# A change to a kernel

A Trainium2 kernel in raw Bass. Each change is traced through the code before it is run; then its result is given, and at the end why.

## The inputs

From the reference program:

~~~python
D_MODEL = 1024
BATCH = 1
SEQ = 256
DEPTH = 1
CHUNK = 64
N_MEM = 256
EPS = 1e-6
NEG_INF = -1e30
N_NORMS = 6
BRANCH_DIM = D_MODEL // 2
N_BRANCH = 3
HEAD_DIM = 64
A_Q_HEADS = BRANCH_DIM // HEAD_DIM
A_KV_HEADS = 2
A_GROUP = A_Q_HEADS // A_KV_HEADS
A_Q_DIM = A_Q_HEADS * HEAD_DIM
A_KV_DIM = A_KV_HEADS * HEAD_DIM
WINDOW = 128
WINDOW_CHUNKS = WINDOW // CHUNK
ATT_BLOCK = 128
SGU_CHUNK = 128
SGU_GROUPS = 4
SGU_DIM = BRANCH_DIM
SGU_GROUP_DIM = SGU_DIM // SGU_GROUPS
POOL_WINDOWS = (2, 4, 8, 16)
POOL_GROUPS = 4
POOL_DIM = BRANCH_DIM
POOL_GROUP_DIM = POOL_DIM // POOL_GROUPS
IN_SIZES = (A_Q_DIM, A_KV_DIM, A_KV_DIM, SGU_DIM, SGU_DIM, POOL_DIM, N_BRANCH * D_MODEL)
IN_DIM = A_Q_DIM + 2 * A_KV_DIM + 2 * SGU_DIM + POOL_DIM + N_BRANCH * D_MODEL
MEM_HEADS = 4
MEM_HEAD_DIM = 128
MEM_DIM = MEM_HEADS * MEM_HEAD_DIM
D_FF = 4 * D_MODEL
DEPTH_2 = 2
N_A = DEPTH_2 // 2
N_B = DEPTH_2 - N_A
N_HEADS = D_MODEL // HEAD_DIM
N_META = 16
BLOCK = 128
CONV_WIDTH = 3
def setup_inputs(seed=0):
    out = dict(first_inputs(seed))
    for name, value in second_inputs(seed + 1).items():
        if name != "x":
            out[name + "_2"] = value
    return out
def setup_inputs(seed=0):
    import zlib
    import numpy as np
    out = dict(_drawn_inputs(seed))
    spreads = {}
    factors = {'attn_sinks': 8.0,
     'norm_mix_g_2': 5.196,
     'norm_ffn_g_2': 4.959,
     'ffn_conv_b_2': 8.0,
     'rw_w1_2': 8.0,
     'rw_w2_2': 8.0,
     'rw_a0_2': 4.356,
     'rw_a1_2': 4.645,
     'rw_a2_2': 4.725,
     'rw_lnx_g_2': 64.0,
     'rw_lnx_b_2': 64.0,
     'kv_norm_g_2': 26.658,
     'final_norm_g_2': 8.082}
    for name, (base, spread) in spreads.items():
        noise = np.random.default_rng([zlib.crc32(name.encode()), seed]).standard_normal(out[name].shape)
        drawn = base * np.exp(spread * noise) if base else spread * noise
        out[name] = __import__('jax').numpy.asarray(drawn.astype(out[name].dtype))
    for name, factor in factors.items():
        out[name] = (out[name] * factor).astype(out[name].dtype)
    return out
~~~

## The kernel

This version passes the check below. Parts that the changes do not touch are left out, as marked.

~~~python
from contextlib import ExitStack
import numpy as np
import concourse.bass as bass
from concourse import mybir
ALU = mybir.AluOpType
ACT = mybir.ActivationFunctionType
F32 = mybir.dt.float32
AX_X = mybir.AxisListType.X
P = 128
D = 1024
KT = D // P
S = 256
META = 16
L = S + META
RING = 8
BLK = 8 * P
EPS = 1e-6
GN_EPS = 64e-5
NEG = -1e30
GB = 4
N_QKV, N_SU, N_SV, N_PC, N_GATE = 6, 4, 4, 4, 24
N_IN = N_QKV + N_SU + N_SV + N_PC + N_GATE
FF = 4096 // P
F2 = 2816 // P
F2B = 3
STREAM = [("in", N_IN), ("branch", 12), ("out", 8), ("mem_kv", 8), ("mem_q", 4), ("mem_o", 4),
# ... lines 27 to 31 left out
FIRST = {}
# ... lines 33 to 36 left out
N_BLOCKS = _n
COLS = {}
# ... lines 39 to 45 left out
N_COLS = _n
CH = 32
LEVELS = (1, 2, 4, 8, 16)
def shape_constants():
# ... lines 50 to 52 left out
    parts = {
# ... lines 54 to 62 left out
        "scan": np.tile((np.arange(L) % CH != 0).astype(np.float32), (P, 1)),
# ... lines 64 to 75 left out
    parts["inv_cnt"] = np.tile(np.concatenate([1.0 / np.minimum(t, w) for w in (2, 4, 8, 16)]), (P, 1))
    at, n = {}, 0
    for k, v in parts.items():
        at[k] = (n, n + v.shape[1])
        n += v.shape[1]
    return np.concatenate([np.asarray(v, np.float32) for v in parts.values()], axis=1), at
CONSTS, CONST_AT = shape_constants()
class Chain:
    def __init__(self, eng, sem):
        self.eng, self.sem, self.n, self.loop = eng, sem, 0, None
    def __call__(self, ins):
        ins.then_inc(self.sem, 1)
        self.n += 1
        self.eng.wait_ge(self.sem, self.n if self.loop is None else self.loop * self.per + self.n)
    def enter(self, index, per):
        self.loop, self.per, self.base = index, per, self.n
    def leave(self, times):
        assert self.n - self.base == self.per, (self.n - self.base, self.per)
        self.loop, self.n = None, self.base + self.per * times
class Marks:
    def __init__(self, sem, names):
        self.sem, self.names, self.next = sem, names.split(), 0
    def reach(self, ins, name):
        assert self.names[self.next % len(self.names)] == name, (self.names[self.next], name)
        self.next += 1
        ins.then_inc(self.sem, 1)
    def wait(self, eng, name, it=None):
        n = self.names.index(name) + 1
        eng.wait_ge(self.sem, n if it is None else it * len(self.names) + n)
class Space:
    def __init__(self, tensor, width):
        self.t, self.width, self.at = tensor, width, 0
    def take(self, *dims):
        n = int(np.prod(dims))
        a = self.t[:, self.at:self.at + n]
        self.at += n
        assert self.at <= self.width, (self.at, self.width)
        if len(dims) == 2:
            return a.rearrange("p (a b) -> p a b", a=dims[0])
        if len(dims) == 4:
            return a.rearrange("p (a b c d) -> p a b c d", a=dims[0], b=dims[1], c=dims[2])
        if len(dims) == 3:
            return a.rearrange("p (a b c) -> p a b c", a=dims[0], b=dims[1])
        return a
def program(nc, stream, x_t, mem_t, meta_t, cols_d, consts_d, sinks_d, ws_t, b_sp, w_pool,
            w1_d, a1_d, g1_d, w2_d, a2_d, g2_d, out_t):
    with ExitStack() as ctx:
        def sem(name):
            return ctx.enter_context(nc.semaphore(name))
        ring = ctx.enter_context(nc.sbuf_tensor("ring", [P, RING, BLK], F32))
        consts = ctx.enter_context(nc.sbuf_tensor("consts", [P, CONSTS.shape[1]], F32))
        cols = ctx.enter_context(nc.sbuf_tensor("cols", [P, N_COLS], F32))
        res = ctx.enter_context(nc.sbuf_tensor("res", [P, KT, L], F32))
        small = ctx.enter_context(nc.sbuf_tensor("small", [P, 64], F32))
        rs = ctx.enter_context(nc.sbuf_tensor("rs", [P, L], F32))
        width = (212863 // 4) - (RING * BLK + CONSTS.shape[1] + N_COLS + KT * L + 64 + L) - 16
        width -= width % 8
        arena = ctx.enter_context(nc.sbuf_tensor("arena", [P, width], F32))
        ps = ctx.enter_context(nc.psum_tensor("ps", [P, 8, 512], F32))
        def const(name, rows=P):
            a, b = CONST_AT[name]
            return consts[0:rows, a:b]
        def col(name, k, rows=P):
            return cols[0:rows, COLS[name] + k:COLS[name] + k + 1]
        def col_wide(name, k, n, t):
            a = COLS[name] + k
            return cols[:, a:a + n].unsqueeze(2).to_broadcast([P, n, t])
        def over(a, n):
            return a.unsqueeze(1).to_broadcast([P, n, a.shape[1]])
        ident = const("ident")
# ... lines 146 to 182 left out
        act_chain, dve_chain, pool_chain = sem("act_chain"), sem("dve_chain"), sem("pool_chain")
# ... lines 184 to 200 left out
        NORM = {n: i + 1 for i, n in enumerate(
            ["mem", "in", "sgu", "out", "hm", "ym", "hf", "yf",
             "r1", "f1", "kv", "f2", "fin"])}
        def arrived(eng, b, it=None):
            v = 16 * (b // RING + 1)
            eng.wait_ge(landed[b % RING], v if it is None else it * 16 + v)
        two = Space(arena, width)
        r_y, k2, vv, lw, bb, gg, kkn = [two.take(KT, L) for _ in range(7)]
# ... lines 209 to 212 left out
        two.at = lora_at
# ... lines 214 to 220 left out
        two.at = loop_at
        TW = [P, P, META]
        AW = 4 * L
        def sq_blocks(buf, n):
            w = TW[n]
            return buf[0:w, 512 * n:512 * n + 4 * w].rearrange("p (a b) -> p a b", a=4)
        ar = two.take(2, 2, L)
        yy_at = two.at
        bt, kt_ = two.take(2, L), two.take(2, L)
        yy = arena[:, yy_at:yy_at + AW]
        exps = two.at
        cum, ep, en, epre = two.take(2, L), two.take(2, L), two.take(2, L), two.take(2, L)
        maps = arena[:, exps:exps + 2048].rearrange("p (c e j) -> p c e j", c=8, e=4)
        eh = two.take(2, S)
        wu_at = two.at
        bh, kh, vst = two.take(2, S), two.take(2, S), two.take(2, L)
        wu = arena[:, wu_at:wu_at + 12 * P].rearrange("p (n e j) -> p n e j", n=3, e=4)
        lev_at = two.at
        levs = [two.take(AW) for _ in LEVELS[1:]]
        bhx, khx = [arena[:, lev_at + 2048 * i:lev_at + 2048 * (i + 1)].rearrange(
            "p (n f c j) -> p n f c j", n=2, f=4, c=4) for i in range(2)]
        s_at = two.at
        ab, tm, _ = two.take(AW), two.take(AW), two.take(9 * 256 - 2 * AW)
        states = arena[:, s_at:s_at + 9 * 256].rearrange("p (c e j) -> p c e j", c=9, e=4)
        tmt, rb, ak, rk = two.take(AW), two.take(AW), two.take(AW), two.take(AW)
        qq = ak
        vtk, bhk, khk = two.take(3, 2, P), two.take(2, 2, P), two.take(2, 2, P)
        rhs_ = two.take(3, 4, P)
        ecs = two.take(4, 8)
        v_low = two.take(2, 4, P)
        print("two loop", two.at, width)
        three = Space(arena, width)
        hf = three.take(KT, L)
        sqb = three.take(KT, L)
        cu = three.take(4, L)
# ... lines 256 to 260 left out
        ZW = L + (L - P) + META
# ... lines 262 to 265 left out
        ZC = [0, L, L + L - P]
# ... lines 267 to 275 left out
        def tiles_of(m):
            return range(3) if 2 * m <= META else range(2)
        def top(n):
            return LEVELS[-1] if n < 2 else META // 2
        def per_level(*kinds):
            return " " + " ".join(f"{k}{m}_{n}" for m in LEVELS[1:] for k in kinds for n in tiles_of(m)) + " "
        STAGES_A = "a0_0 a0_1 a1_0 a1_1 a2_0 a2_1"
        rp = Marks(sem("chunk_pe"), "turned ends " + STAGES_A + per_level("y", "u") +
                   "akv_0 akv_1 akv_2 wu_0 wu_1 wu_2 pg_0 pg_1 "
                   "s1 s2 q_0 s3 q_1 s4 q_2 s5 s6 s7 s8 yo_0 yo_1 yo_2")
        ra = Marks(sem("chunk_act"), "exps vturned turned " + STAGES_A.replace("a", "ab") + per_level("y") +
                   "eye wu_0 wu_1 wu_2 q_0 q_1 q_2")
        rd = Marks(sem("chunk_dve"), "cum ar bk hats turned ends a0_0 a0_1 t0_0 a1_0 a1_1 t0_1 a2_0 a2_1 t0_2" + per_level("t") +
                   "akv_0 akv_1 akv_2 p_0 p_1 s1 s2 s3 s4 s5 s6 s7 s8 yo_0 yo_1 yo_2")
        rl = Marks(sem("chunk_pool"), "v " + per_level("x") + "bhx khx")
        ffc, ffs, ffm = sem("conv_tap"), sem("conv_silu"), sem("conv_product")
        k_staged, k_z, k_vt, k_vk, k_abs, k_exp, k_ln, k_zr, k_l1, k_l, k_sfx, k_arg, k_w, k_o, k_od = [
            sem("stick_" + x) for x in ("staged z vt vk abs exp ln zr l1 l sfx arg w o od").split()]
        zeroed = sem("pads_zeroed")
        CHUNK_LINKS = 5
        def take_wait(eng):
            eng.sem_inc(passed, 1)
        def gps(n, w=L):
            return ps[:, n, 0:w]
        def second_sync(sp):
            for i in range(4):
                if i < 3:
                    sp.wait_ge(norm_part, 3 * 7 + i + 1)
                else:
                    sp.wait_ge(normed, 9)
                sp.dma_start(out_t[:, 2 * i:2 * i + 2, :], hf[:, 2 * i:2 * i + 2, META:L]).then_inc(stored, 16)
            sp.wait_ge(stored, 16 * 4)
        def second_tensor(pe, mm, tiles, total):
            total(6, xm[0], KT, L, "r1", squares=(2, 9))
            pe.wait_ge(ld_l, 16 * 7)
            def lora_in(buf, w, m0, m1, bank, mark, k_mix):
                pe.wait_ge(mixed, k_mix)
                for k in range(KT):
                    last = mm(ps[0:m1 - m0, bank, 0:L], w[:, k, m0:m1], buf[:, k, :], k == 0, k == KT - 1)
                if mark:
                    pe2.reach(last, mark)
# ... lines 317 to 327 left out
            def lora_out(w, src, j0, w_b=None, src_b=None):
                for n in range(KT):
                    j = j0 + n
                    pe.wait_ge(ev["lora"], j + 1)
                    o = gps(4 + j % GB)
                    last = mm(o, w[0:src.shape[0], n * P:(n + 1) * P], src, True, w_b is None)
                    if w_b is not None:
                        last = mm(o, w_b[0:32, n * P:(n + 1) * P], src_b, False, True)
                    last.then_inc(lora_mm, 1)
# ... lines 337 to 346 left out
            def to_heads(src, bank, mark):
                for n in range(KT):
                    last = mm(ps[0:16, bank, 0:L], const("to_head")[:, n * 16:(n + 1) * 16], src[:, n, :],
                              n == 0, n == KT - 1)
                pe2.reach(last, mark)
            def from_heads(src, name, j0=0):
                for n in range(KT):
                    pe.wait_ge(ev[name], j0 + n + 1)
                    mm(gps(4 + n % GB), const("from_head")[0:16, n * P:(n + 1) * P], src[0:16, :]
                       ).then_inc(head_mm, 1)
# ... lines 357 to 365 left out
            with pe.Fori(0, 4) as it:
                chunk_tensor(pe, mm, it)
            rd.wait(pe, "yo_2", 3)
            to_heads(r_y, 4, "y_sum")
            dve2.wait(pe, "mu")
# ... lines 371 to 417 left out
        def chunk_tensor(pe, mm, it):
            tr = nc.tensor.transpose
            def head(e):
                p, q = e // 2, e % 2
                return p, q, slice(64 * p, 64 * p + 64)
            rd.wait(pe, "ar", it)
            for n in range(2):
                for q in range(2):
# ... lines 426 to 430 left out
            for q in range(2):
                tr(ps[0:META, 5, q * P:(q + 1) * P], ar[:, 0, q, S:L], ident)
                tr(ps[0:META, 5, (2 + q) * P:(3 + q) * P], vst[:, q, S:L], ident)
            rd.wait(pe, "hats", it)
            for n in range(2):
                for q in range(2):
# ... lines 437 to 443 left out
            for n in range(3):
                t0, w = n * P, TW[n]
                for p in range(2):
                    if n == 0 and p == 0:
                        ra.wait(pe, "turned", it)
                        rd.wait(pe, "ends", it)
                    elif n:
                        rd.wait(pe, f"a{n - 1}_{p}", it)
                        ra.wait(pe, f"ab{n - 1}_{p}", it)
                    if n == 2:
                        take_wait(pe)
# ... lines 455 to 464 left out
            for li, m in enumerate(LEVELS[1:]):
                for n in tiles_of(m):
                    w = TW[n]
                    rd.wait(pe, "t0_2" if li == 0 and n == 0 else f"{prev}_{n}", it)
                    rl.wait(pe, f"x{m}_{n}", it)
                    if n == 2:
# ... lines 471 to 475 left out
                for n in tiles_of(m):
                    w = TW[n]
                    ra.wait(pe, f"y{m}_{n}", it)
                    o2 = 64 if n == 2 else 0
                    if n == 2:
# ... lines 481 to 488 left out
            for n in range(3):
                w = TW[n]
                rd.wait(pe, f"t{top(n)}_{n}", it)
                if n == 2:
                    take_wait(pe)
# ... lines 494 to 497 left out
            for n in range(3):
                w = TW[n]
                rd.wait(pe, f"akv_{n}", it)
                if n == 2:
                    take_wait(pe)
                for e in range(4):
                    last = mm(ps[0:w, 3 + n, e * P:(e + 1) * P], sq_blocks(tmt, n)[:, e, :], rhs_[0:w, n, e, :])
                rp.reach(last, f"wu_{n}")
            ra.wait(pe, "wu_2", it)
            rl.wait(pe, "khx", it)
            for n in range(2):
# ... lines 509 to 514 left out
                rp.reach(last, f"pg_{n}")
            def state(c):
                rd.wait(pe, f"s{c - 1}" if c > 1 else "p_1", it)
                take_wait(pe)
                rows = slice(64, P) if c == 1 else slice(0, P)
                for e in range(4):
                    last = mm(ps[0:64, 0, 64 * e:64 * e + 64], maps[rows, c - 1, e, :], states[rows, c - 1, e, :])
                rp.reach(last, f"s{c}")
            def queries(n):
                w = TW[n]
                for e in range(4):
                    p, q, r = head(e)
                    o = ps[0:64, 1 + n, e * w:(e + 1) * w]
                    mm(o, wu[0:w, n, e, 0:64], sq_blocks(rb, n)[:, e, :], True, False)
                    last = mm(o, const("ident")[:, r], ar[:, 1, q, n * P:n * P + w], False, True)
                rp.reach(last, f"q_{n}")
            state(1)
            for c in range(2, 9):
                state(c)
                if c < 5:
                    queries(c - 2)
            rd.wait(pe, "s8", it)
            for n in range(3):
                w = TW[n]
                ra.wait(pe, f"q_{n}", it)
                for e in range(4):
                    p, q, r = head(e)
# ... lines 542 to 551 left out
        def qb(n):
            w = TW[n]
            return qq[:, 512 * n:512 * n + 4 * w].rearrange("p (a b) -> p a b", a=4)
        def stick_units(eng, turn):
            turn(0, None)
            turn(1, None)
            with eng.Fori(0, 2) as it:
                turn(2, it)
                turn(3, it)
            for t in range(6, 10):
                turn(t, None)
        def unit(eng, s, u, it):
            if u >= 0:
                eng.wait_ge(s, u + 1 if it is None else it * 2 + (u + 1))
# ... lines 566 to 607 left out
        def load_lora(act):
            for dst, src in ((w1s, w1_d), (a1s, a1_d), (g1s, g1_d), (w2s[0:64, :], w2_d), (a2s[0:64, :], a2_d),
                             (g2s, g2_d[0:P, :]), (g2t[0:32, :], g2_d[P:160, :])):
                act.dma_start(dst, src).then_inc(ld_l, 16)
        def second_scalar(act, link, f, root, squares_of_res):
# ... lines 613 to 628 left out
                    ins = f(bb[:, n, :], src, ACT.Sigmoid, bias=col("a0", n))
                else:
                    ins = cp(gg[:, n, :], src)
                ins.then_inc(ev["lora"], 1)
            dve2.wait(act, "kk_floor")
            act2m.reach(f(s16a[0:16, :], s16a[0:16, :], ACT.Sqrt), "kk_root")
            with act.Fori(0, 4) as it:
                chunk_scalar(act, it)
            dve2.wait(act, "var")
            f(s16a[0:16, :], s16a[0:16, :], ACT.Sqrt).then_inc(y_root, 1)
            for n in range(KT):
                act.wait_ge(ev["exp_kk"], GB + 16 + n + 1)
                ins = f(kkn[:, n, :], kkn[:, n, :], ACT.Identity, scale=col("lnx_g", n), bias=col("lnx_b", n))
                ins.then_inc(lnx, 1)
            squares_of_res(sqb, res, ev["rw_o"], GB, 2)
# ... lines 644 to 651 left out
        def ffn_scalar(act, f, root, name, layer, which):
# ... lines 653 to 657 left out
            def pair(m, it=None):
                for s in (2 * m, 2 * m + 1):
                    add = (lambda v: v) if it is None else (lambda v: it * 8 + v)
                    addp = (lambda v: v) if it is None else (lambda v: it * 4 + v)
                    act.wait_ge(used, add(b + s + 1))
                    act.wait_ge(ffm, addp(m0 + m + 1))
                    if it is None:
                        sc, bi = cols[:, wc + s:wc + s + 1], cols[:, bc + s:bc + s + 1]
                    else:
                        sc, bi = cols[:, bass.ds(it * 8 + (wc + s), 1)], cols[:, bass.ds(it * 8 + (bc + s), 1)]
                    f(cu[:, s % 4, :], gps(s % GB), ACT.Identity, scale=sc, bias=bi).then_inc(ffc, 1)
                act.wait_ge(ev[name + "_up"], add(GB + 2 * m + 1))
                f(cu[:, (2 * m) % 4, :], cu[:, (2 * m) % 4, :], ACT.Silu).then_inc(ffs, 1)
            with act.Fori(0, 5) as it:
                for m in range(4):
                    pair(m, it)
            for m in (20, 21):
                pair(m)
        def chunk_scalar(act, it):
            f, cp = nc.scalar.activation, nc.scalar.copy
            rd.wait(act, "cum", it)
            f(ep, cum, ACT.Exp)
            f(en, cum, ACT.Exp, scale=-1.0)
            f(epre, epre, ACT.Exp)
            ra.reach(f(eh, eh, ACT.Exp), "exps")
            rp.wait(act, "turned", it)
            src = ps[:, 0, :].rearrange("p (n q r j) -> p n q r j", n=2, q=2, r=2)
            for n in range(2):
                for r in range(2):
                    cp(rhs_[:, n, 2 * r:2 * r + 2, 0:64], src[:, n, :, r, :])
            ra.reach(cp(vtk[:, 0:2], ps[:, 1, :].rearrange("p (n q j) -> p n q j", n=2, q=2)), "vturned")
            ra.reach(cp(bhk, ps[:, 2, :].rearrange("p (n q j) -> p n q j", n=2, q=2)), "turned")
            for n in range(3):
                w = TW[n]
                for p in range(2):
                    rp.wait(act, f"a{n}_{p}", it)
                    ra.reach(cp(sq_blocks(ab, n)[:, 2 * p:2 * p + 2, :],
                                ps[0:w, p, 0:4 * w].rearrange("p (q k t) -> p q k t", q=2, k=2)[:, :, 0, :]),
                             f"ab{n}_{p}")
            ybank = [0, 1, 6]
            for m in LEVELS[1:]:
                for n in tiles_of(m):
                    w = TW[n]
                    rp.wait(act, f"y{m}_{n}", it)
                    ra.reach(cp(sq_blocks(yy, n), ps[0:w, ybank[n], 0:4 * w].rearrange(
                        "p (a b) -> p a b", a=4)), f"y{m}_{n}")
            ra.reach(cp(states[64:P, 0:8].rearrange("p c e j -> p (c e) j"),
                        const("ident")[64:P, 64:P].unsqueeze(1).to_broadcast([64, 32, 64])), "eye")
            for n in range(3):
                w = TW[n]
                rp.wait(act, f"wu_{n}", it)
                ra.reach(cp(wu[0:w, n], ps[0:w, 3 + n, :].rearrange("p (a b) -> p a b", a=4)), f"wu_{n}")
            for n in range(3):
                w = TW[n]
                rp.wait(act, f"q_{n}", it)
                ra.reach(cp(qb(n)[0:64], ps[0:64, 1 + n, 0:4 * w].rearrange("p (a b) -> p a b", a=4)), f"q_{n}")
        def stick_scalar(act, f, t, it):
            if t <= 7:
                u, b = t, t % 2
# ... lines 717 to 719 left out
                unit(act, k_z, u, it)
                f(ee[b], ps[:, 2 * b:2 * b + 2, 0:ZW], ACT.Abs, scale=0.125).then_inc(k_abs, 1)
                unit(act, k_abs, u, it)
                f(ee[b], ee[b], ACT.Exp, scale=-1.0).then_inc(k_exp, 1)
                unit(act, k_exp, u, it)
                f(ee[b], ee[b], ACT.Ln, bias=one_c).then_inc(k_ln, 1)
            if 1 <= t <= 8:
                u, b = t - 1, (t - 1) % 2
                unit(act, k_arg, u, it)
                f(ee[b], zs[b], ACT.Exp).then_inc(k_w, 1)
        def second_vector(dve, link, v, tt, stt, ts, inverse_root, residual, normed_to, take):
            cpv = v.tensor_copy
# ... lines 732 to 759 left out
            pe2.wait(dve, "kk_sum")
            dve2.reach(ts(s16a[0:16, :], ps[0:16, 4, 0:L], 1e-24, None, ALU.max), "kk_floor")
            pe2.wait(dve, "rk_sum")
            link(cpv(s16b[0:16, :], ps[0:16, 5, 0:L]))
            act2m.wait(dve, "kk_root")
            dve2.reach(v.reciprocal(s16a[0:16, :], s16a[0:16, :]), "kk_inv")
            def heads_times(dst, src, name, mm0, op=ALU.mult, ext=None):
                for n in range(KT):
                    dve.wait_ge(head_mm, mm0 + n + 1)
                    if ext is not None:
                        ext(n)
                    tt(dst[:, n, :], src[:, n, :], gps(4 + n % GB), op).then_inc(ev[name], 1)
            heads_times(kkn, kkn, "exp_kk", 0)
            dve.wait_ge(ev["exp_kk"], GB + 8)
            dve2.reach(tt(bb, kkn, bb, ALU.mult), "kkn")
            dve2.wait(dve, "kkn")
            v.memset(ecs, 0.0)
            link(v.memset(v_low, 0.0))
            with dve.Fori(0, 4) as it:
                link.enter(it, CHUNK_LINKS)
                chunk_vector(dve, link, it, v, tt, stt, cpv)
                link.leave(4)
            rd.wait(dve, "yo_2", 3)
            pe2.wait(dve, "y_sum")
            dve2.reach(ts(s16a[0:16, :], ps[0:16, 4, 0:L], 1.0 / 64, None, ALU.mult), "mu")
            heads_times(kkn, r_y, "exp_kk", 8, ALU.subtract)
            dve.wait_ge(ev["exp_kk"], GB + 16)
            dve2.reach(tt(lw, kkn, kkn, ALU.mult), "yc_sq")
# ... lines 788 to 797 left out
            def add_to_res(name, per):
                for j in range(KT):
                    dve.wait_ge(used, FIRST[name] + per * (j + 1))
                    tt(res[:, j, :], res[:, j, :], gps(j % GB), ALU.add).then_inc(ev[name], 1)
# ... lines 802 to 818 left out
            normed_to(hf, 13, L, 9)
        def ffn_vector(dve, link, tt, stt, normed_to, add_to_res, name, layer, which):
            dve.wait_ge(ev["rw_o" if layer == 0 else "sb_o"], GB + 8)
            link(tt(hf, res[:], col_wide("ffn_g", 8 * layer, KT, L), ALU.mult))
# ... lines 823 to 825 left out
            def pair(m, it=None):
                add = (lambda x: x) if it is None else (lambda x: it * 8 + x)
                addp = (lambda x: x) if it is None else (lambda x: it * 4 + x)
                for s in (2 * m, 2 * m + 1):
                    dve.wait_ge(ffc, add(layer * 2 * F2 + s + 1))
                    for back, tap in ((1, 1), (2, 0)):
                        at = wc + tap * 2 * F2 + s
                        w = cols[:, at:at + 1] if it is None else cols[:, bass.ds(it * 8 + at, 1)]
                        c = cu[:, s % 4, back:L]
                        ins = stt(out=c, in0=ps[:, s % GB, 0:L - back], scalar=w, in1=c, op0=ALU.mult,
                                  op1=ALU.add)
                        if back == 1:
                            link(ins)
                        else:
                            ins.then_inc(ev[name + "_up"], 1)
                dve.wait_ge(ev[name + "_up"], add(GB + 2 * m + 2))
                dve.wait_ge(ffs, addp(layer * F2 + m + 1))
                dst = act2[:, m, :] if it is None else act2[:, bass.ds(it * 4 + m, 1), :]
                tt(dst, cu[:, (2 * m) % 4, :], cu[:, (2 * m + 1) % 4, :], ALU.mult).then_inc(ffm, 1)
# ... lines 845 to 848 left out
                link.leave(5)
            for m in (20, 21):
                pair(m)
            add_to_res(name + "_down", F2B)
        def masks(name, w, n):
            return const(name, w)[:, 0:w].unsqueeze(1).to_broadcast([w, n, w])
        def chunk_vector(dve, link, it, v, tt, stt, cpv):
            two_ = bass.ds(it * 2, 2)
            for q in range(2):
                link(v.tensor_tensor_scan(cum[:, q, :], const("scan"),
                                          lw[:, bass.ds(it * 2 + q, 1), :].rearrange("p a b -> p (a b)"),
                                          0.0, ALU.mult, ALU.add))
            tt(epre, cum, lw[:, two_, :], ALU.subtract)
            c4 = cum[:, :, 0:S].rearrange("p q (c t) -> p q c t", c=8)
            rd.reach(tt(eh.rearrange("p q (c t) -> p q c t", c=8),
                        c4[:, :, :, CH - 1:CH].to_broadcast([P, 2, 8, CH]), c4, ALU.subtract), "cum")
            ra.wait(dve, "exps", it)
            stt(out=ar[:, 0], in0=kkn[:, two_, :], scalar=-1.0, in1=epre, op0=ALU.mult, op1=ALU.mult)
            rd.reach(tt(ar[:, 1], r_y[:, two_, :], ep, ALU.mult), "ar")
            tt(bt, bb[:, two_, :], en, ALU.mult)
            rd.reach(tt(kt_, k2[:, two_, :], en, ALU.mult), "bk")
            tt(bh, bb[:, two_, 0:S], eh, ALU.mult)
            rd.reach(tt(kh, k2[:, two_, 0:S], eh, ALU.mult), "hats")
            rp.wait(dve, "turned", it)
            cpv(khk, ps[:, 3, :].rearrange("p (n q j) -> p n q j", n=2, q=2))
            last = ps[0:META, 5, :].rearrange("p (k q r j) -> p k q r j", k=2, q=2, r=2)
            for r in range(2):
                cpv(rhs_[0:META, 2, 2 * r:2 * r + 2, 0:64], last[:, 0, :, r, :])
            rd.reach(cpv(vtk[0:META, 2], ps[0:META, 5, 256:512].rearrange("p (q j) -> p q j", q=2)), "turned")
            rp.wait(dve, "ends", it)
            rd.reach(cpv(ecs[0:64], ps[0:64, 4, 0:32].rearrange("p (e c) -> p e c", e=4)), "ends")
            for n in range(3):
                w = TW[n]
                for p in range(2):
                    rp.wait(dve, f"a{n}_{p}", it)
                    ab_rb = ps[0:w, p, 0:4 * w].rearrange("p (q k t) -> p q k t", q=2, k=2)
                    ak_rk = ps[0:w, 2 + p, 0:4 * w].rearrange("p (q k t) -> p q k t", q=2, k=2)
                    def half(buf):
                        return sq_blocks(buf, n)[:, 2 * p:2 * p + 2, :]
                    tt(half(ak), ak_rk[:, :, 0, :], masks("chunk_strict", w, 2), ALU.mult)
                    tt(half(rk), ak_rk[:, :, 1, :], masks("chunk_incl", w, 2), ALU.mult)
                    tt(half(tm), ps[0:w, 4 + p, 0:2 * w].rearrange("p (q t) -> p q t", q=2),
                       masks("level1t", w, 2), ALU.mult)
                    ra.wait(dve, f"ab{n}_{p}", it)
                    rd.reach(tt(half(rb), ab_rb[:, :, 1, :], masks("chunk_incl", w, 2), ALU.mult), f"a{n}_{p}")
                link(tt(sq_blocks(tmt, n), sq_blocks(ab, n), masks("level1", w, 4), ALU.mult))
                tt(sq_blocks(tm, n), sq_blocks(tm, n), masks("ident", w, 4), ALU.add)
                rd.reach(tt(sq_blocks(tmt, n), sq_blocks(tmt, n), masks("ident", w, 4), ALU.add), f"t0_{n}")
            tt(maps, const("ident")[:, 0:64].unsqueeze(1).unsqueeze(1).to_broadcast([P, 8, 4, 64]),
               ecs.rearrange("p e c -> p c e").unsqueeze(3).to_broadcast([P, 8, 4, 64]), ALU.mult)
            uabank, ubbank = [2, 4, 7], [3, 5, 7]
            for m in LEVELS[1:]:
                for n in tiles_of(m):
                    w = TW[n]
                    o2 = 64 if n == 2 else 0
                    rp.wait(dve, f"u{m}_{n}", it)
                    if m != top(n):
                        tt(sq_blocks(tm, n), sq_blocks(tm, n),
# ... lines 907 to 909 left out
                                ALU.add), f"t{m}_{n}")
            for n in range(3):
                w = TW[n]
                rp.wait(dve, f"akv_{n}", it)
                rd.reach(cpv(rhs_[0:w, n, :, 64:P], ps[0:w, n, 0:256].rearrange("p (a b) -> p a b", a=4)),
                         f"akv_{n}")
            for n in range(2):
                rp.wait(dve, f"pg_{n}", it)
                at = maps[:, 4 * n:4 * n + 4].rearrange("p c e j -> p e c j")
                rd.reach(tt(at, at, ps[:, 4 * n:4 * n + 4, 0:256].rearrange("p e (c j) -> p e c j", c=4), ALU.add),
                         f"p_{n}")
            for c in range(1, 9):
                rp.wait(dve, f"s{c}", it)
                rd.reach(cpv(states[0:64, c], ps[0:64, 0, 0:256].rearrange("p (e j) -> p e j", e=4)), f"s{c}")
            for n in range(3):
                w = TW[n]
                rp.wait(dve, f"yo_{n}", it)
                take_wait(dve)
                rd.reach(cpv(r_y[:, two_, n * P:n * P + w],
                             ps[:, 5 + n, 0:2 * w].rearrange("p (q t) -> p q t", q=2)), f"yo_{n}")
        def stick_vector(dve, t, it, v, tt, stt, ts, cpv):
            diag = [(ZC[i], min(P, L - i * P)) for i in range(3)]
            rest = [(P, L), (L + P, L + P + META)]
# ... lines 933 to 947 left out
            if t <= 7:
                unit(dve, k_ln, t, it)
                unit(dve, k_zr, t, it)
                stt(out=ll[b], in0=ll[b], scalar=-1.0, in1=ee[b], op0=ALU.mult,
                    op1=ALU.subtract).then_inc(k_l1, 1)
                unit(dve, k_l1, t, it)
                for a, w in diag:
# ... lines 955 to 957 left out
            if t >= 2:
                u = t - 2
                unit(dve, k_o, u, it)
                dst = oT[:, u, :] if it is None else oT[:, bass.ds(it * 2 + u, 1), :]
                if it is not None:
                    take_wait(dve)
                cpv(dst, ps[:, 6, 0:L]).then_inc(k_od, 1)
        def second_gpsimd(pool, link, g):
            with pool.Fori(0, 4) as it:
                rd.wait(pool, "cum", it)
                rl.reach(g.tensor_copy(vst, vv[:, bass.ds(it * 2, 2), :]), "v")
                for li, m in enumerate(LEVELS[1:]):
                    for n in tiles_of(m):
                        w = TW[n]
                        if li == 0:
                            ra.wait(pool, f"ab{n}_1", it)
                        rl.reach(g.tensor_tensor(sq_blocks(levs[li], n), sq_blocks(ab, n),
                                                 const(f"level{m}", w)[:, 0:w].unsqueeze(1).to_broadcast(
                                                     [w, 4, w]), ALU.mult), f"x{m}_{n}")
                g.tensor_copy(v_low[:, :, :, 64:P], vtk[:, 0:2].rearrange("p n q (r j) -> p n (q r) j", r=2))
                chunk_of = const("chunk_incl")[:, CH - 1:P:CH].unsqueeze(1).unsqueeze(3)
                rp.wait(pool, "y16_1", it)
                ra.wait(pool, "turned", it)
                for dst, src, mark in ((bhx, bhk, "bhx"), (khx, khk, "khx")):
                    for n in range(2):
                        last = g.tensor_tensor(
                            dst[:, n], src[:, n].rearrange("p q (r j) -> p (q r) j", r=2).unsqueeze(2)
                            .to_broadcast([P, 4, 4, 64]), chunk_of.to_broadcast([P, 4, 4, 64]), ALU.mult)
                    rl.reach(last, mark)
            pool.wait_ge(zeroed, 1)
            pool.wait_ge(ev["sb_q"], GB + KT)
            for u in range(2):
                stage_unit(pool, g, u, None)
            with pool.Fori(0, 3) as it:
                for u in (2, 3):
                    stage_unit(pool, g, u, it)
        def stage_unit(pool, g, u, it):
            b = u % 2
            unit(pool, k_z, u - 2, it)
            at = slice(u, u + 1) if it is None else bass.ds(it * 2 + u, 1)
            if it is not None:
                take_wait(pool)
            g.tensor_copy(kst[:, b:b + 1, 0:L], kT[:, at, :])
            g.tensor_copy(vs2[:, b:b + 1, 0:L], vT[:, at, :])
            g.tensor_copy(qst[:, b:b + 1, :], qT[:, at, :]).then_inc(k_staged, 1)
# ... lines 1003 to 1021 left out
        def _(pe):
            def mm(out, lhs, rhs, start=True, stop=True):
                return nc.tensor.matmul(out, lhs, rhs, start=start, stop=stop)
            def tiles(name, b0, n, rhs, t, j0=0, ev_sem=None, norm=None):
                e = ev_sem or ev[name]
                def body(s, it=None):
                    b, j = b0 + s, j0 + s
                    arrived(pe, b, it)
                    pe.wait_ge(e, j + 1 if it is None else it * RING + (j + 1))
                    for k in range(KT):
                        if norm and s == 0:
                            slice_done(norm_part, normed, norm, k)
                        last = mm(ps[:, j % GB, 0:t], ring[:, b % RING, k * P:(k + 1) * P], rhs[:, k, :],
                                  k == 0, k == KT - 1)
                    last.then_inc(used, 1)
# ... lines 1037 to 1043 left out
            def slice_done(part, whole, which, k):
                if k in (0, 2, 4):
                    pe.wait_ge(part, 3 * which[0] + k // 2 + 1)
                elif k == 6:
                    pe.wait_ge(whole, which[1])
            def total(bank, src, n, t, which, matrix="mean", squares=None):
                for k in range(n):
                    if squares:
                        slice_done(sq_part, sqd, squares, k)
                    last = mm(ps[:, bank, 0:t], const(matrix), src[:, k, :], k == 0, k == n - 1)
                last.then_inc(summed, 1)
# ... lines 1055 to 1221 left out
        def _(act):
            link = Chain(act, act_chain)
            f = nc.scalar.activation
            def root(bank, t, scale=1.0, which=0):
                act.wait_ge(summed, which)
                f(rs[:, 0:t], ps[:, bank, 0:t], ACT.Sqrt, bias=eps_c, scale=scale).then_inc(rooted, 1)
            for dst, src in ((sink_sb, sinks_d), (wst, ws_t), (wpl, w_pool), (bsp[0:1, :], b_sp),
                             (res[:, :, 0:META], meta_t)):
# ... lines 1230 to 1253 left out
            for e in range(8):
                link(f(sc1[:, e, :], sc1[:, e, :], ACT.Exp, bias=small[:, 16 + e:17 + e],
                       accum_out=small[:, 24 + e:25 + e]))
            f(small[:, 32:40], small[:, 32:40], ACT.Exp).then_inc(at_p, 1)
            act.wait_ge(at_m, 2)
            for e in range(8):
# ... lines 1260 to 1282 left out
            def squares_of_y(name, n, t, g, sc, sqv=None, ybuf=None, n0=0):
                for j in range(n):
                    act.wait_ge(ev[name], GB + j + 1)
                    ins = f(sq2(sqv)[:, j, :], sq2(ybuf, 1)[:, j, :], ACT.Square)
                    if j < n - 1:
                        link(ins)
                    else:
                        ins.then_inc(sqd, 1)
                        act.wait_ge(sqd, sc)
                for j in range(n):
                    last = f(sq2(ybuf, 1)[:, j, :], sq2(ybuf, 1)[:, j, :], ACT.Copy, scale=col(g[0], g[1] + j))
                last.then_inc(yg_done, 1)
            def squares_of_res(dst, src, done, n0, per=1):
                for i in range(4):
                    act.wait_ge(done, n0 + per * (i + 1))
                    f(dst[:, 2 * i:2 * i + 2, :], src[:, 2 * i:2 * i + 2, :], ACT.Square).then_inc(
                        sq_part if i < 3 else sqd, 1)
            def sq2(x, d=0):
                return x if x is not None else (y1 if d else sq)
# ... lines 1302 to 1338 left out
            def inverse_root(which, t):
                dve.wait_ge(rooted, which)
                link(v.reciprocal(rs[:, 0:t], rs[:, 0:t]))
            def residual(which, t, x, yv, up=None):
                dve.wait_ge(yg_done, up)
                inverse_root(which, t)
                for i in range(4):
                    c = slice(2 * i, 2 * i + 2)
                    link(tt(yv[:, c, :], yv[:, c, :], over(rs[:, 0:t], 2), ALU.mult))
                    tt(x[:, c, :], x[:, c, :], yv[:, c, :], ALU.add).then_inc(res_up, 1)
                dve.wait_ge(res_up, 4 * up)
            def normed_to(dst, which, t, n):
                inverse_root(which, t)
                for i in range(4):
                    part = dst[:, 2 * i:2 * i + 2, :]
                    tt(part, part, over(rs[:, 0:t], 2), ALU.mult).then_inc(norm_part if i < 3 else normed, 1)
# ... lines 1355 to 1435 left out
            def take(name, b, n, dst, t, per=1):
                for j in range(n):
                    dve.wait_ge(used, b + per * (j + 1))
                    v.tensor_copy(dst[:, j, :], ps[:, j % GB, 0:t]).then_inc(ev[name], 1)
# ... lines 1440 to 1508 left out
def blocks_of(w):
    k, n = w.shape
    kt = k // P
    b = w.reshape(kt, P, n // P, P).transpose(2, 1, 0, 3)
    return b.reshape(n // P, P, kt * P)
def deep_blocks(w, per):
    b = blocks_of(w)
    n = b.shape[0]
    out = np.zeros((n, P, per * BLK), w.dtype)
    out[:, :, :b.shape[2]] = b
    return out.reshape(n, P, per, BLK).transpose(0, 2, 1, 3).reshape(n * per, P, BLK)
def feature_tiles(x):
    return np.ascontiguousarray(x.T.reshape(-1, P, x.shape[0]).transpose(1, 0, 2))
def columns(*vectors):
    return [np.asarray(v).reshape(-1, P).T for v in vectors]
def kernel(**a):
# ... lines 1525 to 1557 left out
    ins = {
        "stream": stream, "x_t": feature_tiles(a["x"][0]), "mem_t": feature_tiles(a["mem"][0]),
        "meta_t": feature_tiles(a["meta_tokens_2"]), "cols": np.ascontiguousarray(cols),
        "consts": CONSTS, "sinks": np.tile(a["attn_sinks"], (P, 1)),
# ... lines 1562 to 1568 left out
    args = [nc.dram_tensor("in_" + n, v.shape, mybir.dt.from_np(v.dtype), kind="ExternalInput").ap()
            for n, v in ins.items()]
    out = nc.dram_tensor("out_t", (P, KT, S), F32, kind="ExternalOutput").ap()
# ... lines 1572 to 1576 left out
~~~

## The check

Each version is built for the chip and then run in the instruction-level simulator with its race detector on. The run must end, and the outputs must be finite and agree with the reference within bounds. A version can fail by a data race, a semaphore race, a deadlock, NaN or inf, wrong values, a read of memory that it has not written, or a refusal by the build. The simulator fills memory that was never written with NaN and refuses most reads of bytes that still belong to an earlier tile.

## Change 1, to the kernel above

~~~diff
--- before.py
+++ after.py
@@ -228,9 +228,7 @@
         yy_at = two.at
         bt, kt_ = two.take(2, L), two.take(2, L)
         yy = arena[:, yy_at:yy_at + AW]
-        exps = two.at
         cum, ep, en, epre = two.take(2, L), two.take(2, L), two.take(2, L), two.take(2, L)
-        maps = arena[:, exps:exps + 2048].rearrange("p (c e j) -> p c e j", c=8, e=4)
         eh = two.take(2, S)
         wu_at = two.at
         bh, kh, vst = two.take(2, S), two.take(2, S), two.take(2, L)
@@ -245,7 +243,9 @@
         tmt, rb, ak, rk = two.take(AW), two.take(AW), two.take(AW), two.take(AW)
         qq = ak
         vtk, bhk, khk = two.take(3, 2, P), two.take(2, 2, P), two.take(2, 2, P)
+        rhs_at = two.at
         rhs_ = two.take(3, 4, P)
+        maps = [arena[:, at:at + 1024].rearrange("p (c e j) -> p c e j", c=4, e=4) for at in (rhs_at, yy_at)]
         ecs = two.take(4, 8)
         v_low = two.take(2, 4, P)
         print("two loop", two.at, width)
@@ -283,11 +283,12 @@
         rp = Marks(sem("chunk_pe"), "turned ends " + STAGES_A + per_level("y", "u") +
                    "akv_0 akv_1 akv_2 wu_0 wu_1 wu_2 pg_0 pg_1 "
                    "s1 s2 q_0 s3 q_1 s4 q_2 s5 s6 s7 s8 yo_0 yo_1 yo_2")
-        ra = Marks(sem("chunk_act"), "exps vturned turned " + STAGES_A.replace("a", "ab") + per_level("y") +
+        ra = Marks(sem("chunk_act"), "vturned turned " + STAGES_A.replace("a", "ab") + per_level("y") +
                    "eye wu_0 wu_1 wu_2 q_0 q_1 q_2")
-        rd = Marks(sem("chunk_dve"), "cum ar bk hats turned ends a0_0 a0_1 t0_0 a1_0 a1_1 t0_1 a2_0 a2_1 t0_2" + per_level("t") +
+        rd = Marks(sem("chunk_dve"), "ar bk hats turned ends a0_0 a0_1 t0_0 a1_0 a1_1 t0_1 a2_0 a2_1 t0_2" + per_level("t") +
                    "akv_0 akv_1 akv_2 p_0 p_1 s1 s2 s3 s4 s5 s6 s7 s8 yo_0 yo_1 yo_2")
         rl = Marks(sem("chunk_pool"), "v " + per_level("x") + "bhx khx")
+        decays_summed, decays_up = sem("decays_summed"), sem("decays_up")
         ffc, ffs, ffm = sem("conv_tap"), sem("conv_silu"), sem("conv_product")
         k_staged, k_z, k_vt, k_vk, k_abs, k_exp, k_ln, k_zr, k_l1, k_l, k_sfx, k_arg, k_w, k_o, k_od = [
             sem("stick_" + x) for x in ("staged z vt vk abs exp ln zr l1 l sfx arg w o od").split()]
@@ -518,7 +519,8 @@
                 take_wait(pe)
                 rows = slice(64, P) if c == 1 else slice(0, P)
                 for e in range(4):
-                    last = mm(ps[0:64, 0, 64 * e:64 * e + 64], maps[rows, c - 1, e, :], states[rows, c - 1, e, :])
+                    last = mm(ps[0:64, 0, 64 * e:64 * e + 64], maps[(c - 1) // 4][rows, (c - 1) % 4, e, :],
+                              states[rows, c - 1, e, :])
                 rp.reach(last, f"s{c}")
             def queries(n):
                 w = TW[n]
@@ -632,8 +634,10 @@
                 ins.then_inc(ev["lora"], 1)
             dve2.wait(act, "kk_floor")
             act2m.reach(f(s16a[0:16, :], s16a[0:16, :], ACT.Sqrt), "kk_root")
-            with act.Fori(0, 4) as it:
+            decays_scalar(act, 0)
+            with act.Fori(0, 3) as it:
                 chunk_scalar(act, it)
+            chunk_scalar(act, 3, True)
             dve2.wait(act, "var")
             f(s16a[0:16, :], s16a[0:16, :], ACT.Sqrt).then_inc(y_root, 1)
             for n in range(KT):
@@ -673,13 +677,15 @@
                     pair(m, it)
             for m in (20, 21):
                 pair(m)
-        def chunk_scalar(act, it):
+        def decays_scalar(act, t):
+            f = nc.scalar.activation
+            act.wait_ge(decays_summed, t + 1)
+            f(ep, cum, ACT.Exp)
+            f(epre, epre, ACT.Exp)
+            f(en, cum, ACT.Exp, scale=-1.0)
+            f(eh, eh, ACT.Exp).then_inc(decays_up, 1)
+        def chunk_scalar(act, it, last_turn=False):
             f, cp = nc.scalar.activation, nc.scalar.copy
-            rd.wait(act, "cum", it)
-            f(ep, cum, ACT.Exp)
-            f(en, cum, ACT.Exp, scale=-1.0)
-            f(epre, epre, ACT.Exp)
-            ra.reach(f(eh, eh, ACT.Exp), "exps")
             rp.wait(act, "turned", it)
             src = ps[:, 0, :].rearrange("p (n q r j) -> p n q r j", n=2, q=2, r=2)
             for n in range(2):
@@ -707,6 +713,8 @@
                 w = TW[n]
                 rp.wait(act, f"wu_{n}", it)
                 ra.reach(cp(wu[0:w, n], ps[0:w, 3 + n, :].rearrange("p (a b) -> p a b", a=4)), f"wu_{n}")
+            if not last_turn:
+                decays_scalar(act, it + 1)
             for n in range(3):
                 w = TW[n]
                 rp.wait(act, f"q_{n}", it)
@@ -763,6 +771,9 @@
             link(cpv(s16b[0:16, :], ps[0:16, 5, 0:L]))
             act2m.wait(dve, "kk_root")
             dve2.reach(v.reciprocal(s16a[0:16, :], s16a[0:16, :]), "kk_inv")
+            decays_vector(dve, link, 0, v, tt)
+            v.memset(ecs, 0.0)
+            link(v.memset(v_low, 0.0))
             def heads_times(dst, src, name, mm0, op=ALU.mult, ext=None):
                 for n in range(KT):
                     dve.wait_ge(head_mm, mm0 + n + 1)
@@ -773,12 +784,11 @@
             dve.wait_ge(ev["exp_kk"], GB + 8)
             dve2.reach(tt(bb, kkn, bb, ALU.mult), "kkn")
             dve2.wait(dve, "kkn")
-            v.memset(ecs, 0.0)
-            link(v.memset(v_low, 0.0))
-            with dve.Fori(0, 4) as it:
+            with dve.Fori(0, 3) as it:
                 link.enter(it, CHUNK_LINKS)
                 chunk_vector(dve, link, it, v, tt, stt, cpv)
-                link.leave(4)
+                link.leave(3)
+            chunk_vector(dve, link, 3, v, tt, stt, cpv, True)
             rd.wait(dve, "yo_2", 3)
             pe2.wait(dve, "y_sum")
             dve2.reach(ts(s16a[0:16, :], ps[0:16, 4, 0:L], 1.0 / 64, None, ALU.mult), "mu")
@@ -852,17 +862,18 @@
             add_to_res(name + "_down", F2B)
         def masks(name, w, n):
             return const(name, w)[:, 0:w].unsqueeze(1).to_broadcast([w, n, w])
-        def chunk_vector(dve, link, it, v, tt, stt, cpv):
-            two_ = bass.ds(it * 2, 2)
+        def decays_vector(dve, link, t, v, tt):
             for q in range(2):
                 link(v.tensor_tensor_scan(cum[:, q, :], const("scan"),
-                                          lw[:, bass.ds(it * 2 + q, 1), :].rearrange("p a b -> p (a b)"),
+                                          lw[:, bass.ds(t * 2 + q, 1), :].rearrange("p a b -> p (a b)"),
                                           0.0, ALU.mult, ALU.add))
-            tt(epre, cum, lw[:, two_, :], ALU.subtract)
+            tt(epre, cum, lw[:, bass.ds(t * 2, 2), :], ALU.subtract)
             c4 = cum[:, :, 0:S].rearrange("p q (c t) -> p q c t", c=8)
-            rd.reach(tt(eh.rearrange("p q (c t) -> p q c t", c=8),
-                        c4[:, :, :, CH - 1:CH].to_broadcast([P, 2, 8, CH]), c4, ALU.subtract), "cum")
-            ra.wait(dve, "exps", it)
+            tt(eh.rearrange("p q (c t) -> p q c t", c=8), c4[:, :, :, CH - 1:CH].to_broadcast([P, 2, 8, CH]),
+               c4, ALU.subtract).then_inc(decays_summed, 1)
+        def chunk_vector(dve, link, it, v, tt, stt, cpv, last_turn=False):
+            two_ = bass.ds(it * 2, 2)
+            dve.wait_ge(decays_up, it + 1)
             stt(out=ar[:, 0], in0=kkn[:, two_, :], scalar=-1.0, in1=epre, op0=ALU.mult, op1=ALU.mult)
             rd.reach(tt(ar[:, 1], r_y[:, two_, :], ep, ALU.mult), "ar")
             tt(bt, bb[:, two_, :], en, ALU.mult)
@@ -894,8 +905,6 @@
                 link(tt(sq_blocks(tmt, n), sq_blocks(ab, n), masks("level1", w, 4), ALU.mult))
                 tt(sq_blocks(tm, n), sq_blocks(tm, n), masks("ident", w, 4), ALU.add)
                 rd.reach(tt(sq_blocks(tmt, n), sq_blocks(tmt, n), masks("ident", w, 4), ALU.add), f"t0_{n}")
-            tt(maps, const("ident")[:, 0:64].unsqueeze(1).unsqueeze(1).to_broadcast([P, 8, 4, 64]),
-               ecs.rearrange("p e c -> p c e").unsqueeze(3).to_broadcast([P, 8, 4, 64]), ALU.mult)
             uabank, ubbank = [2, 4, 7], [3, 5, 7]
             for m in LEVELS[1:]:
                 for n in tiles_of(m):
@@ -913,9 +922,16 @@
                 rp.wait(dve, f"akv_{n}", it)
                 rd.reach(cpv(rhs_[0:w, n, :, 64:P], ps[0:w, n, 0:256].rearrange("p (a b) -> p a b", a=4)),
                          f"akv_{n}")
+            rp.wait(dve, "wu_2", it)
             for n in range(2):
+                tt(maps[n], const("ident")[:, 0:64].unsqueeze(1).unsqueeze(1).to_broadcast([P, 4, 4, 64]),
+                   ecs[:, :, 4 * n:4 * n + 4].rearrange("p e c -> p c e").unsqueeze(3).to_broadcast(
+                       [P, 4, 4, 64]), ALU.mult)
+            for n in range(2):
+                if n == 1 and not last_turn:
+                    decays_vector(dve, link, it + 1, v, tt)
                 rp.wait(dve, f"pg_{n}", it)
-                at = maps[:, 4 * n:4 * n + 4].rearrange("p c e j -> p e c j")
+                at = maps[n].rearrange("p c e j -> p e c j")
                 rd.reach(tt(at, at, ps[:, 4 * n:4 * n + 4, 0:256].rearrange("p e (c j) -> p e c j", c=4), ALU.add),
                          f"p_{n}")
             for c in range(1, 9):
@@ -964,7 +980,7 @@
                 cpv(dst, ps[:, 6, 0:L]).then_inc(k_od, 1)
         def second_gpsimd(pool, link, g):
             with pool.Fori(0, 4) as it:
-                rd.wait(pool, "cum", it)
+                pool.wait_ge(rp.sem, it * len(rp.names))
                 rl.reach(g.tensor_copy(vst, vv[:, bass.ds(it * 2, 2), :]), "v")
                 for li, m in enumerate(LEVELS[1:]):
                     for n in tiles_of(m):
~~~

### Trace

1. The hunks in order.
 - Layout: `maps` leaves `exps` (over `cum, ep, en, epre`) and becomes two 1024-column pieces, at `rhs_at` (over `rhs_`) and at `yy_at` (over `bt, kt_`, `yy`).
 - Marks: "exps" leaves `ra`, "cum" leaves `rd`; new semaphores `decays_summed`, `decays_up`.
 - PE `state(c)`: index `(c-1)//4`, `(c-1)%4`.
 - ACT: `decays_scalar(act, 0)`, `Fori(0, 3)`, then a static fourth turn. The exps of the next turn follow the `wu` copies.
 - DVE start: `decays_vector(..., 0, ...)` and the memsets of `ecs`, `v_low` move ahead of `heads_times`; `Fori(0, 3)`, `link.leave(3)`, static turn 3.
 - DVE turn: the scans move out, the `maps` products move behind `wu_2`, and the next decays go between `p_0` and `pg_1`.
 - Pool: `rd.wait(pool, "cum", it)` becomes `pool.wait_ge(rp.sem, it * len(rp.names))`.

2. Sizes. `rhs_` is 3*4*128 = 1536 columns and `maps[0]` takes 1024. `yy` is 4*272 = 1088 and `maps[1]` takes 1024. Both fit, and the arena does not grow. Indices: c=1 to 4 gives piece 0, entries 0 to 3; c=5 to 8 gives piece 1, entries 0 to 3. The `p_n` addition covers chunks 4n to 4n+3 as before.

3. Does `maps[0]` destroy live `rhs_`? The wu matmuls read `rhs_[0:w, n, e, :]`, and DVE issues the products only after `rp.wait(dve, "wu_2", it)`. PE finishes matmuls in program order, so all printed reads are over. The next writer of `rhs_` is ACT after `rp.wait(act, "turned", it)` of the next turn, a PE increment behind s1 to s4. Lines 542 to 551, the yo matmuls, are left out, so a read of `rhs_` there cannot be excluded or asserted.

4. Does `maps[1]` destroy live `yy`, `bt` or `kt_`? The `yy` copies are read by the u matmuls, which precede wu_2 on PE. In the next turn DVE writes `bt` after its own `rp.wait(dve, "yo_2", it)`, behind s8. This alias closes by that wait.

5. Link count. In the loop there are three `link(tt(sq_blocks(tmt, n)...))` and two scans, 5 = `CHUNK_LINKS`. Before: 1 memset link + 4*5 = 21. After: 2 scans + 1 memset + 15 + 3 = 21. Later thresholds stay right. Turn 3 runs with `self.loop` None and n = base + 15, which is also right.

6. Decay counters. ACT turn 0 waits `decays_summed` 1 and raises `decays_up` to 1. DVE in turn 0 waits `decays_up` 1, and later raises `decays_summed` to 2. ACT after wu_2 waits it+2 = 2, and DVE turn 1 waits 2. A middle trip, it=2: ACT waits 4, DVE turn 3 waits 4. The last turn adds none. Can this form a cycle? ACT needs DVE past `pg_0`. PE raises pg_0 after `ra` wu_2 and `rl` khx, both ahead of ACT's wait. No cycle.

7. Are `cum`, `ep`, `en`, `epre`, `eh` free when rewritten? DVE has consumed them by "hats", and ACT finished reading `cum` before `decays_up`. PE's possible reads for "ends" are in left-out lines but precede pg_0 on PE, and ACT rewrites `ep` only after the DVE increment behind `rp.wait(dve, "pg_0")`. Since `maps` no longer lies there, the early rewrite harms no state.

8. The early DVE start. `decays_vector` turn 0 comes after `act2m.wait(dve, "kk_root")`, and ACT reaches that mark after its lora evacuations. DVE has also waited for kk_sum and rk_sum. The origins of `s16a` and the lora weights are left out. Nothing printed shows a live reader hit by these writes.

9. Same-engine accesses around the new products. DVE now issues:
 - `tt(maps[0], ...)`
 - `tt(maps[1], ...)`
 - `rp.wait(dve, "pg_0", it)`
 - `tt(at, at, ps[...])` with `at` over `maps[0]`.
 Which wait covers the completion of `tt(maps[0])`? The product carries no increment. pg_0 is raised by PE after `ra.wait(pe, "wu_2", it)` and `rl.wait(pe, "khx", it)`, neither of which follows the product. So no semaphore orders this write with the read of the same 1024 columns.

10. Does the engine itself order it? The Trainium skill's VectorE page says the DRAIN does not make a same-engine read after a write safe. It also says that one intervening DVE op removed the stale read in measurement. Here `tt(maps[1])` intervenes for n=0, so the silicon result may be right, yet no semaphore edge exists. The printed code elsewhere puts a link on such pairs: `link(tt(yv...))`, the tap with `back == 1`, the scans before `epre`. For n=1 on turns 0 to 2, the links of `decays_vector` cover `maps[1]`. On turn 3 they are skipped, and only the n=0 addition stands between. In the old position a chain of t marks, PE u matmuls and DVE waits for u covered the product.

11. The Pool wait. The old one, `rd.wait(pool, "cum", 0)`, required 1 and placed Pool behind DVE's scans. The removed block therefore also carried the order "after `vv` is filled and after earlier users of the `vst` bytes". The new wait at it=0 is `rp.sem >= 0 * len(rp.names)` = 0, true at kernel start.

12. Does another printed line hold Pool back at it=0? The next statement is `rl.reach(g.tensor_copy(vst, vv[:, bass.ds(it * 2, 2), :]), "v")`. The next Pool wait, `ra.wait(pool, "ab0_1")`, comes after it, and `zeroed` and `sb_q` come after the loop. The caller of `second_gpsimd` is left out, so a wait there cannot be ruled out, but inside the function nothing orders the first copy.

13. What would the first copy meet? `vv` is an arena slice filled by the second layer's projection on another engine. `vst` lies in the arena too, shared with earlier-phase tiles through `two.at = lora_at` and `two.at = loop_at`. Pool could reach the copy long before `vv` is written, reading it while the producer's write is unordered. PE's wait on "v" would then admit a stale `vst`.

14. Later Pool trips: it=1 waits for all of PE's turn-0 marks, so `wu` (which covers part of `vst`) has been read by PE through yo_2. ACT's `wu` copies precede that. Trips 1 to 3 are sound for `vst`. `levs[0]` is rewritten after `ab0_1` of its own turn, unchanged.

15. The moved memset of `v_low`: Pool writes columns 64:P after the ab marks, which follow DVE's start of turn 0, so the zeros come first. `ecs` rows 64:P are zero before the products, which start after wu_2. Both are sound.

16. Weighing. Counters, aliases and liveness hold. Two orders are missing. The Pool copy of `vv` in trip 0 has no wait in its function, where the old wait supplied one. The `maps[0]` product and its addition have no completion edge, on every turn. Both are unordered accesses to the same SBUF bytes, and the Pool one is met first. Hidden caller waits could rescue the Pool copy, and a detector that accepts an intervening Vector op could rescue the other. The forecast is a data race.

Verdict before the run: it fails with a data race (chance of passing: 22 in 100).

### Result

The version failed with a data race.

~~~text
RaceCondition: Single-core race (core 0)
READ(arena) without proper synchronization with prior op WRITE(arena) which is DVE instruction #26, but this READ is only synchronized with DVE instructions through #16.
Prior Instruction I-5053 : DVE TensorTensor out=[dt.float32@arena_set+4608:[[38256, 128], [1, 1024]]] in=[dt.float32@arena_set+4608:[[38256, 128], [1, 1024]], dt.float32@cols_set+56:[[568, 128], [1, 4], [0, 256]]] op=AluOpType.mult  update:S[dve_chain]++1
Current Instruction I-6990 :  PL TensorCopy out=[dt.float32@arena_set+21664:[[38256, 128], [1, 544]]] in=[dt.float32@arena_set:R[Pool_tmp_6999][[38256, 128], [1, 544]]]  update:S[chunk_pool]++1
~~~

## Trying a fix

Steps 11 to 13 found it: I-6990 is the 544-column `vst` copy in trip 0. DVE #26, I-5053, writes 4608 to 5631 under `vv`; Pool is synchronized through #16. Pool needs DVE's "kkn". Step 9's unlinked `maps` products need links too, making `CHUNK_LINKS` 7.

~~~diff
--- before.py
+++ after.py
@@ -294,5 +294,5 @@
             sem("stick_" + x) for x in ("staged z vt vk abs exp ln zr l1 l sfx arg w o od").split()]
         zeroed = sem("pads_zeroed")
-        CHUNK_LINKS = 5
+        CHUNK_LINKS = 7
         def take_wait(eng):
             eng.sem_inc(passed, 1)
@@ -925,7 +925,7 @@
             rp.wait(dve, "wu_2", it)
             for n in range(2):
-                tt(maps[n], const("ident")[:, 0:64].unsqueeze(1).unsqueeze(1).to_broadcast([P, 4, 4, 64]),
-                   ecs[:, :, 4 * n:4 * n + 4].rearrange("p e c -> p c e").unsqueeze(3).to_broadcast(
-                       [P, 4, 4, 64]), ALU.mult)
+                link(tt(maps[n], const("ident")[:, 0:64].unsqueeze(1).unsqueeze(1).to_broadcast([P, 4, 4, 64]),
+                        ecs[:, :, 4 * n:4 * n + 4].rearrange("p e c -> p c e").unsqueeze(3).to_broadcast(
+                            [P, 4, 4, 64]), ALU.mult))
             for n in range(2):
                 if n == 1 and not last_turn:
@@ -980,4 +980,5 @@
                 cpv(dst, ps[:, 6, 0:L]).then_inc(k_od, 1)
         def second_gpsimd(pool, link, g):
+            dve2.wait(pool, "kkn")
             with pool.Fori(0, 4) as it:
                 pool.wait_ge(rp.sem, it * len(rp.names))
~~~

"kkn" puts Pool behind DVE's work before the loop, as "cum" did, and DVE reaches it without Pool's loop. The `rp.sem` wait still guards `wu` on trips 1 to 3. Each looped turn has three `tmt` links, two products and two scans, 7; turn 3 adds 5 statically. The remaining risk is the early decays and memsets over bytes whose earlier users stand in left-out lines. A pass is more likely than not. Chance of passing: 77 in 100.

The patched version passed the check.

The run confirms that no reported race remains, in the simulator only; the patched version was not run on a chip. The patch cures the `vv` read. "Pool needs DVE's "kkn"" is too strong for the write that the message names: `decays_summed` at 1 also follows DVE #26. The lines that fill `vv` are left out, so whether that earlier wait would cover them too is not shown. One link after both products would do. No run tested the links alone, so they are not proven needed.

## Why change 1 failed

The rule: a read on another engine than the writer's needs a wait that covers the earlier write to the same bytes. It comes from the message, and the Trainium skill says that engines synchronize only through semaphores. Before the change, Pool's wait for "cum" supplied that order on trip 0.

A chip would be harmed (not run): Pool may copy old bytes into `vst`, which PE transposes, and may overwrite earlier-phase data there.

The trace in hindsight. The forecast was right. Steps 11 to 13 decided it, and they hold on the missing order.

Step 12 left waits in the caller open; the message shows that any such wait did not put Pool behind the DVE write. Step 13's "on another engine" for the filler of `vv` and its "PE's wait on "v"" rested on left-out lines, and the write that the message names is an earlier one on the same bytes (4 by 256 columns, not tiles of 272), a clash that step 13 named only for `vst`. Steps 3, 7 and 8 also leaned on unseen lines.

The second suspect, the `maps` product before its addition (steps 9 and 10), was not reported. The patched version links both products. Whether the checker would flag their absence alone is not run.

To carry over. When a loop's wait is swapped for one scaled by the trip index, evaluate it at trip 0, and list what the removed wait ordered besides the loop's own buffers, such as the first read of an arena slice shared with earlier phases.
